# A change to a kernel

A Trainium2 kernel in raw Bass. Each change is traced through the code before it is run; then its result is given, and at the end why.

## The inputs

From the reference program:

~~~python
D_MODEL = 2048
BATCH = 1
SEQ = 512
DEPTH = 1
DEC_BATCH = 1
DEC_SEQ = 32
PAST_LEN = 256
CHUNK = 64
EPS = 1e-6
D_CONV = D_MODEL // 2
CONV_WIDTH = 31
CONV_STATE = CONV_WIDTH - 1
N_HEADS = 8
D_HEAD = 64
D_VHEAD = 2 * D_HEAD
D_ATTN = N_HEADS * D_VHEAD
ROPE_THETA = 10000.0
Q_BLOCK = 128
NEG_INF = -1e30
PEER_HEADS = 8
PEER_NKEYS = 128
PEER_EXPERTS = PEER_NKEYS * PEER_NKEYS
PEER_DKEY = 128
PEER_TOPK = 16
PEER_BLOCK = 128
OFF_GLU_A = 0
OFF_GLU_B = OFF_GLU_A + D_CONV
OFF_Q = OFF_GLU_B + D_CONV
OFF_K = OFF_Q + N_HEADS * 2 * D_HEAD
OFF_V = OFF_K + N_HEADS * 2 * D_HEAD
OFF_GATE_C = OFF_V + D_ATTN
OFF_GATE_A = OFF_GATE_C + D_MODEL
D_IN_PROJ = OFF_GATE_A + D_MODEL
kernel_name = "hybrid_conformer_diffattn_peer_stream_step"
_drawn_inputs = setup_inputs
def setup_inputs(seed: int = 0) -> dict:
    key = jax.random.key(seed)
    ks = jax.random.split(key, 32)
    nrm = jax.random.normal
    f = jnp.float32
    L = DEPTH
    return {
        'x_prompt': nrm(ks[0], (BATCH, SEQ, D_MODEL), f),
        'x_sample': nrm(ks[1], (DEC_BATCH, DEC_SEQ, D_MODEL), f),
        'cache_attn_k': nrm(ks[2], (L, DEC_BATCH, PAST_LEN, N_HEADS, 2, D_HEAD), f),
        'cache_attn_v': nrm(ks[3], (L, DEC_BATCH, PAST_LEN, N_HEADS, D_VHEAD), f),
        'state_conv': nrm(ks[4], (L, DEC_BATCH, CONV_STATE, D_CONV), f) * 0.5,
        'norm1_g': 1.0 + 0.02 * nrm(ks[5], (L, D_MODEL), f),
        'w_in': nrm(ks[6], (L, D_MODEL, D_IN_PROJ), f) * D_MODEL ** -0.5,
        'conv_dw_w': nrm(ks[7], (L, CONV_WIDTH, D_CONV), f) * CONV_WIDTH ** -0.5,
        'conv_dw_b': 0.02 * nrm(ks[8], (L, D_CONV), f),
        'conv_ln_g': 1.0 + 0.02 * nrm(ks[9], (L, D_CONV), f),
        'conv_ln_b': 0.02 * nrm(ks[10], (L, D_CONV), f),
        'w_conv_out': nrm(ks[11], (L, D_CONV, D_MODEL), f) * D_CONV ** -0.5,
        'q_norm_g': 1.0 + 0.02 * nrm(ks[12], (L, D_HEAD), f),
        'k_norm_g': 1.0 + 0.02 * nrm(ks[13], (L, D_HEAD), f),
        'lambda_q1': 0.1 * nrm(ks[14], (L, D_HEAD), f),
        'lambda_k1': 0.1 * nrm(ks[15], (L, D_HEAD), f),
        'lambda_q2': 0.1 * nrm(ks[16], (L, D_HEAD), f),
        'lambda_k2': 0.1 * nrm(ks[17], (L, D_HEAD), f),
        'subln_g': 1.0 + 0.02 * nrm(ks[18], (L, D_VHEAD), f),
        'w_attn_out': nrm(ks[19], (L, D_ATTN, D_MODEL), f) * D_ATTN ** -0.5,
        'w_out': nrm(ks[20], (L, D_MODEL, D_MODEL), f) * D_MODEL ** -0.5,
        'norm2_g': 1.0 + 0.02 * nrm(ks[21], (L, D_MODEL), f),
        'peer_wq': nrm(ks[22], (L, D_MODEL, PEER_HEADS * PEER_DKEY), f) * D_MODEL ** -0.5,
        'peer_k1': nrm(ks[23], (L, PEER_NKEYS, PEER_DKEY // 2), f) * (PEER_DKEY // 2) ** -0.5,
        'peer_k2': nrm(ks[24], (L, PEER_NKEYS, PEER_DKEY // 2), f) * (PEER_DKEY // 2) ** -0.5,
        'peer_u': nrm(ks[25], (L, PEER_EXPERTS, D_MODEL), f) * D_MODEL ** -0.5,
        'peer_v': nrm(ks[26], (L, PEER_EXPERTS, D_MODEL), f) * 0.5,
    }
def setup_inputs(seed=0):
    import zlib
    import numpy as np
    out = dict(_drawn_inputs(seed))
    spreads = {}
    factors = {'conv_ln_g': 7.93,
     'conv_ln_b': 8.538,
     'lambda_q1': 3.953,
     'subln_g': 2.691,
     'q_norm_g': 2.923,
     'k_norm_g': 2.78,
     'norm2_g': 2.754}
    for name, (base, spread) in spreads.items():
        noise = np.random.default_rng([zlib.crc32(name.encode()), seed]).standard_normal(out[name].shape)
        drawn = base * np.exp(spread * noise) if base else spread * noise
        out[name] = __import__('jax').numpy.asarray(drawn.astype(out[name].dtype))
    for name, factor in factors.items():
        out[name] = (out[name] * factor).astype(out[name].dtype)
    return out
~~~

## The kernel

This version passes the check below. Parts that the changes do not touch are left out, as marked.

~~~python
import numpy as np
import concourse.bass as bass
from concourse import mybir
from concourse.alu_op_type import AluOpType as ALU
from contextlib import ExitStack
F32 = mybir.dt.float32
F32R = mybir.dt.float32r
U32 = mybir.dt.uint32
ACT = mybir.ActivationFunctionType
AX = mybir.AxisListType
P = 128
TP, TS = 512, 32
T = TP + TS
HT = T // 2
PAST = 256
DM = 2048
NH = 8
DH = 64
KD = DM // P
KC = 8
TAPS = 31
HIST = TAPS - 1
CHUNK = 64
EPS = 1e-6
LAM0 = 0.8 - 0.6
TOPK = 16
NKEY = 128
UNITW = 2048
NZ, NA, NC_, NO, NQ, NU, NV = 72, 8, 8, 16, 8, 128, 128
U_ATT = NZ
U_OUT = NZ + NA + NC_
U_PQ = U_OUT + NO
U_PU = U_PQ + NQ
U_PV = U_PU + NU
UNITS = U_PV + NV
ZPH = 9
QT = TP // P
STEPS = QT + 1
GRP = 8
NGRP = NKEY // GRP
GB = 16
NGB = T // GB
TOPK_UNITS = 6
TT = 5
LN_PIECE = 4
C_COS, C_SIN, C_ID, C_BLK, C_PERM, C_ONES, C_NEG, C_END = np.cumsum([0, TP, TP, P, P, P, P, 64]).tolist()
L_IOTA, L_IOTA16, L_BLK16, L_END = np.cumsum([0, P, 16, P]).tolist()
# ... lines 48 to 51 left out
    def __init__(self, sem):
        self.sem, self.base, self.n, self.trip = sem, 0, 0, None
    def by(self, ins, k=1):
        self.n += k
        return ins.then_inc(self.sem, k)
    def value(self):
        return self.base + self.n
    def loop(self, i, per):
        self.outer = self.base + self.n
        self.base, self.n, self.trip = i * per + self.outer, 0, per
    def endloop(self, rounds):
        assert self.n == self.trip, (self.n, self.trip)
        self.base, self.n = self.outer + rounds * self.trip, 0
def build(nc, w_all, x_t, consts, late, params, lams, keys_t, past_k, past_v, hist,
          y_t, k_t, v_n, cst_p, cst_s):
    ctx = ExitStack()
    with ctx:
# ... lines 69 to 71 left out
            def __init__(self, at, size):
                self.at, self.end = at, at + size
            def take(self, name, shape, dt=F32):
                n = int(np.prod(shape[1:])) * 4
                assert self.at + n <= self.end, (name, self.at + n - self.end)
                t = nc.alloc_sbuf_tensor_at(name, shape, dt, offset=self.at)
                self.at += (n + 31) // 32 * 32
                return t
        BIG = 2 * KD * T * 4
        HALF = BIG // 2
        X0, Y0 = base, base + BIG
# ... lines 83 to 92 left out
        MT = misc.at
        MEND = top
# ... lines 95 to 116 left out
        rs1 = az.take("rs1", [P, T])
        xs = Area(Y0, HALF).take("xs", [P, KD, T])
        a0 = Area(Y0 + HALF, HALF)
        xsq = a0.take("xsq", [P, 2, T])
        xsum = a0.take("xsum", [P, T])
        lam_sb = a0.take("lam_sb", [P, 4, DH])
        am = Area(X0, BIG)
        c_hi = am.take("c_hi", [P, KC, T], F32R)
        c_lo = am.take("c_lo", [P, KC, T], F32R)
# ... lines 126 to 151 left out
        e_t = ag.take("e_t", [P, T])
# ... lines 153 to 156 left out
        late_sb = ag.take("late_sb", [P, L_END])
        GO = ag.at
# ... lines 159 to 169 left out
        ssub = ak.take("ssub", [P, NH * TOPK])
        isel = ak.take("isel", [P, 2, NH * TOPK])
        aw = Area(GO, Y0 + BIG - GO)
        g_st = aw.take("g_st", [P, 2, NKEY, GB])
        oh2 = aw.take("oh2", [P, 8, NKEY], F32R)
        oh1h = aw.take("oh1h", [P, 8, NKEY], F32R)
        oh1l = aw.take("oh1l", [P, 8, NKEY], F32R)
        av = Area(X0, BIG)
        wt_hi = av.take("wt_hi", [P, 2, GRP, T], F32R)
        wt_lo = av.take("wt_lo", [P, 2, GRP, T], F32R)
        avy = Area(Y0, BIG)
        acc = avy.take("acc", [P, KD, T])
        a_st = avy.take("a_st", [P, GRP, T])
        gl_st = avy.take("gl_st", [P, NGB, GRP, GB])
        pair = [ctx.enter_context(nc.psum_tensor(f"pair{i}", [P, 2, 512], F32)) for i in range(2)]
        S = ctx.enter_context(nc.psum_tensor("S", [P, 2, 512], F32))
        TO = ctx.enter_context(nc.psum_tensor("TO", [P, 2, 512], F32))
        PV = [p[:, :, 0:HT] for p in pair]
        SV, TOV = S[:, :, 0:HT], TO[:, :, 0:HT]
        def two(ap):
            return ap.rearrange("p (a b) -> p a b", a=2)
        gate_scr = nc.dram_tensor("gate_scr", (2 * KD, P, T), F32, kind="Internal").ap()
        x2_scr = nc.dram_tensor("x2_scr", (KD, P, T), F32, kind="Internal").ap()
        a_scr = nc.dram_tensor("a_scr", (NKEY, P, T), F32, kind="Internal").ap()
        g_scr = nc.dram_tensor("g_scr", (NGB, P, NKEY, GB), F32, kind="Internal").ap()
        def sem(name):
            return ctx.enter_context(nc.semaphore(name))
        w_loaded = [sem("w_loaded0"), sem("w_loaded1")]
        hi_ready, lo_ready = sem("hi_ready"), sem("lo_ready")
        unit_done = sem("unit_done")
        tile_done = sem("tile_done")
        dve_step, act_step = sem("dve_step"), sem("act_step")
        const_loaded, late_loaded = sem("const_loaded"), sem("late_loaded")
        x_loaded = [sem(f"x_loaded{i}") for i in range(4)]
        xsq_added = sem("xsq_added")
        xhi_ready, xlo_ready, lam_ready, u_zeroed = sem("xhi_ready"), sem("xlo_ready"), sem("lam_ready"), sem("u_zeroed")
        zb_full, z_taken = sem("zb_full"), sem("z_taken")
        sq_ready, stat_ready, std_ready = sem("sq_ready"), sem("stat_ready"), sem("std_ready")
# ... lines 208 to 220 left out
        x2_ready, x2_stored, h2_ready = sem("x2_ready"), [sem("x2_stored0"), sem("x2_stored1")], sem("h2_ready")
# ... lines 222 to 224 left out
        a_stored = [sem("a_stored0"), sem("a_stored1")]
        scores_ready, scores_taken, chosen, chosen_t, chosen_taken = (
            sem("scores_ready"), sem("scores_taken"), sem("chosen"), sem("chosen_t"), sem("chosen_taken"))
        gsum_ready = sem("gsum_ready")
        oh_ready, grp_done, grp_taken = sem("oh_ready"), sem("grp_done"), sem("grp_taken")
        g_stored = [sem("g_stored0"), sem("g_stored1")]
        acc_loaded, al_loaded, gl_loaded, w_prepped = sem("acc_loaded"), sem("al_loaded"), sem("gl_loaded"), sem("w_prepped")
        acc_added, y_stored = sem("acc_added"), sem("y_stored")
        block = ctx.enter_context(nc.Block())
        @block.sync
        def _(sp):
            def load_w(pairno, slot):
                sp.dma_start(raw[:, slot, :], w_all[bass.ds(pairno * 2 + slot, 1)].rearrange("a p n -> p (a n)"))\
                    .then_inc(w_loaded[slot], 16)
            for s in (av_ready, conv_done, cstate_stored, norm_done, v_stored, tr_ready, exp_done, k_stored, sc_ready,
                      o_ready, at_ready, *gate_stored, *a_stored, *g_stored, *x2_stored):
                sp.sem_inc(s, 1)
            for i in range(4):
                sp.dma_start(xs[:, 4 * i:4 * i + 4, :], x_t[:, 4 * i:4 * i + 4, :]).then_inc(x_loaded[i], 16)
                if i in (0, 1):
                    load_w(0, i)
            def z_loads(hp, last):
                for r in range(2):
                    h = hp * 2 + r
                    for i in range(ZPH):
                        n = r * ZPH + i
                        sp.wait_ge(lo_ready, hp * (2 * ZPH) + (n + 1))
                        load_w(hp * ZPH + (n // 2 + 1), n % 2)
                        if i == 1:
                            sp.wait_ge(av_ready, h * STEPS + 1)
                            sp.dma_start(pk[:, :], past_k[bass.ds(h, 1)].rearrange("a p n -> p (a n)"))\
                                .then_inc(past_loaded, 16)
                            sp.wait_ge(cstate_stored, h * 32 + 1)
                            sp.dma_start(pv[:, :, :], past_v[bass.ds(h, 1)].rearrange("a p b n -> p (a b) n"))\
                                .then_inc(past_loaded, 16)
                        if i == 2:
                            sp.wait_ge(conv_done, h + 1)
                            sp.dma_start(u[:, HIST + TP:HIST + TP + HIST],
                                         hist[bass.ds(h, 1)].rearrange("a p n -> p (a n)")).then_inc(hist_loaded, 16)
                        if i == 5:
                            sp.wait_ge(norm_done, h * 3 + 2 + 1)
                            sp.dma_start(k_t[bass.ds(h, 1)].rearrange("a p n -> p (a n)"), kn_t[:, :])\
                                .then_inc(k_stored, 16)
                            sp.wait_ge(v_ready, h + 1)
                            sp.dma_start(v_n[0:TP, bass.ds(h, 1), :].rearrange("(b p) a n -> p b (a n)", p=P), v_tok[:, :, :])\
                                .then_inc(v_stored, 16)
                            sp.dma_start(v_n[TP:T, bass.ds(h, 1), :].rearrange("p a n -> p (a n)"), v_smp[0:TS, :])\
                                .then_inc(v_stored, 16)
                        if i == 7:
                            sp.wait_ge(glu_ready, h + 1)
                            sp.dma_start(cst_p[bass.ds(h, 1)].rearrange("a p n -> p (a n)"), u[:, TP:TP + HIST])\
                                .then_inc(cstate_stored, 16)
                            o = HIST + TP + TS
                            sp.dma_start(cst_s[bass.ds(h, 1)].rearrange("a p n -> p (a n)"), u[:, o:o + HIST])\
                                .then_inc(cstate_stored, 16)
# ... lines 280 to 287 left out
            def merge_loads(v, gate0, tile0):
                for n in range(2):
                    sp.wait_ge(lo_ready, v * 2 + (n + 1 + NZ + tile0 // 2))
                    load_w(v + ((NZ + tile0 // 2) // 2 + 1), n)
                    for k in range(2):
                        ct = v * 4 + (2 * n + k)
                        sp.wait_ge(m_taken, ct + (tile0 + 1))
                        sp.dma_start(gt[:, k, :], gate_scr[bass.ds(ct + gate0, 1)].rearrange("a p n -> p (a n)"))\
                            .then_inc(gt_loaded[k], 16)
# ... lines 297 to 301 left out
            with sp.Fori(0, NO // 2) as v:
                for n in range(2):
                    sp.wait_ge(lo_ready, v * 2 + (n + 1 + U_OUT))
                    load_w(v + (U_OUT // 2 + 1), n)
                    sp.wait_ge(x2_ready, v * 2 + (n + 1))
                    sp.dma_start(xt[:, n, :], x_t[:, bass.ds(v * 2 + n, 1), :].rearrange("p a n -> p (a n)"))\
                        .then_inc(xt_loaded[n], 16)
            sp.wait_ge(unit_done, NZ + NO)
            sp.dma_start(ksb[:, :], keys_t).then_inc(late_loaded, 16)
            sp.dma_start(late_sb[:, :], late).then_inc(late_loaded, 16)
            with sp.Fori(0, (NQ + NU) // 2) as v:
                for n in range(2):
                    sp.wait_ge(lo_ready, v * 2 + (n + 1 + U_PQ))
                    load_w(v + (U_PQ // 2 + 1), n)
            for s in a_stored:
                sp.wait_ge(s, 16 * NU // 2 + 1)
            for s in g_stored:
                sp.wait_ge(s, 16 * NGB // 2 + 1)
            for s in x2_stored:
                sp.wait_ge(s, 16 * KD // 2 + 1)
            sp.wait_ge(oh_ready, NGB * 4)
            sp.wait_ge(grp_done, 2 + NGB * 4)
            def load_ag(g):
                sp.dma_start(a_st[:, :, :], a_scr[bass.ds(g * GRP, GRP)].rearrange("c p n -> p c n")).then_inc(al_loaded, 16)
                sp.dma_start(gl_st[:, :, :, :].rearrange("p b c n -> p b (c n)"),
                             g_scr[:, :, bass.ds(g * GRP, GRP), :].rearrange("b p c n -> p b (c n)"))\
                    .then_inc(gl_loaded, 16)
            load_ag(0)
            sp.dma_start(acc[:, :, :], x2_scr.rearrange("c p n -> p c n")).then_inc(acc_loaded, 16)
            sp.wait_ge(w_prepped, GRP)
            load_ag(1)
            with sp.Fori(0, NGRP - 2) as g:
                for n in range(GRP):
                    sp.wait_ge(lo_ready, g * GRP + (n + 1 + U_PV))
                    load_w(g * (GRP // 2) + (U_PV // 2 + 1 + n // 2), n % 2)
                sp.wait_ge(w_prepped, g * GRP + 2 * GRP)
                load_ag(g + 2)
            for n in range(2 * GRP - 2):
                sp.wait_ge(lo_ready, (NGRP - 2) * GRP + n + 1 + U_PV)
                load_w((NGRP - 2) * (GRP // 2) + U_PV // 2 + 1 + n // 2, n % 2)
            for d in range(KD):
# ... lines 343 to 347 left out
        def _(pool):
            pool.memset(u[:, 0:HIST], 0.0).then_inc(u_zeroed, 1)
            def lo(w, slot):
                pool.wait_ge(hi_ready, w + 1)
                pool.tensor_tensor(w_lo[:, slot, :], raw[:, slot, :], w_hi[:, slot, :].bitcast(F32), ALU.subtract)\
                    .then_inc(lo_ready, 1)
            with pool.Fori(0, U_PU // 2 + 1) as v:
                for n in range(2):
                    lo(v * 2 + n, n)
            pool.wait_ge(rs2_ready, 1)
            with pool.Fori(0, NU // 2) as v:
                for n in range(2):
                    pool.wait_ge(ab_full, v * 2 + (n + 1 + 2))
                    pool.tensor_tensor(ab[:, n, :], ab[:, n, :], rs2[:, :], ALU.mult).then_inc(ab_scaled, 1)
                    lo(v * 2 + (n + U_PU + 2), n)
            with pool.Fori(0, NV // 2 - 1) as v:
# ... lines 364 to 366 left out
        def _(act):
            own = Count(act_step)
            for dst, src in ((cst, consts), (par, params)):
                act.dma_start(dst[:, :], src).then_inc(const_loaded, 16)
            act.dma_start(lam_sb[:, :, :], lams).then_inc(const_loaded, 16)
            act.sem_inc(ab_full, 2)
            def hi(pairno, slot):
                act.wait_ge(w_loaded[slot], pairno * 16 + 16)
                act.activation(w_hi[:, slot, :], raw[:, slot, :], ACT.Copy).then_inc(hi_ready, 1)
            act.wait_ge(const_loaded, 48)
            for k in range(KD):
                act.wait_ge(x_loaded[k // 4], 16)
                if k >= 2:
                    act.wait_ge(xsq_added, k - 1)
                act.activation(xsq[:, k % 2, :], xs[:, k, :], ACT.Square)
                act.activation(h_hi[:, k, :], xs[:, k, :], ACT.Copy, scale=par[:, P_G1 + k:P_G1 + k + 1])\
                    .then_inc(xhi_ready, 1)
                if k in (4, 8):
                    hi(0, k // 4 - 1)
            act.wait_ge(stat_ready, 1)
            act.activation(rs1[:, :], SV, ACT.Sqrt, scale=1.0 / DM, bias=sm[:, S_EPS:S_EPS + 1]).then_inc(std_ready, 1)
            act.wait_ge(lam_ready, 1)
            act.activation(sm[:, S_L + 2:S_L + 4], sm[:, S_L:S_L + 2], ACT.Exp).then_inc(std_ready, 1)
            def std(inv_n):
                act.activation(rstd[:, :], SV, ACT.Sqrt, scale=inv_n, bias=sm[:, S_EPS:S_EPS + 1]).then_inc(std_ready, 1)
# ... lines 392 to 414 left out
            def values_out(h):
                act.wait_ge(vt_ready, h + 1)
                act.wait_ge(v_stored, h * 32 + 1)
                own.by(act.activation(v_tok[:, :, :].rearrange("p b n -> p (b n)"), TO[:, 0, :], ACT.Copy))
                act.activation(v_smp[0:TS, :], TO[0:TS, 1, 0:P], ACT.Copy).then_inc(v_ready, 1)
            def att_exp(g, i):
                pr = TS if i == QT else P
                keys = PAST + TS if i == QT else (i + 1) * P
                act.wait_ge(nmax_ready, g + 1)
                act.wait_ge(tr_ready, g + 1)
                for c in range(2):
                    ins = act.activation(e[0:pr, c, 0:keys], S[0:pr, c, 0:keys], ACT.Exp, scale=DH ** -0.5,
                                         bias=sm[0:pr, S_NM + c:S_NM + c + 1], accum_out=sm[0:pr, S_SUM + c:S_SUM + c + 1])
                    (own.by(ins) if c == 0 else ins.then_inc(exp_done, 1))
            def att_at(g, i):
                act.wait_ge(tr_ready, g + 1 + 1)
                act.wait_ge(av_ready, g + 1)
                if i < QT:
                    act.activation(a_t[:, 0:(i + 1) * P], TO[:, 0, 0:(i + 1) * P], ACT.Copy).then_inc(at_ready, 1)
                else:
                    own.by(act.activation(a_t[:, 0:2 * TS], TO[:, 0, 0:2 * TS], ACT.Copy))
                    act.activation(a_t[0:TS, 2 * TS:3 * TS], TO[0:TS, 0, 2 * TS:3 * TS], ACT.Copy).then_inc(at_ready, 1)
            def att_o(h, g, i):
                w = TS if i == QT else P
                act.wait_ge(av_ready, g + 1 + 1)
                if i == 0:
                    act.wait_ge(norm_done, h * 3 + 1)
                act.activation(oraw[:, i * P:i * P + w], TO[:, 1, 0:w], ACT.Copy).then_inc(o_ready, 1)
                if i == QT:
                    act.wait_ge(o_ready, g + 1 + 1)
                    act.wait_ge(norm_done, h * 3 + 2 + 1)
                    act.activation(sq[:, :], oraw[:, :], ACT.Square).then_inc(sq_ready, 1)
# ... lines 447 to 467 left out
            def merge_hi(v, n, unit0):
                act.wait_ge(tile_done, v * 4 + (2 * n + 2 + 2 * unit0))
                hi(v + ((NZ + unit0) // 2 + 1), n)
# ... lines 471 to 505 left out
            def u_slot(v, n, groups=None):
                m = v * 2 + n
                act.wait_ge(unit_done, m + (1 + NZ + NO + NQ))
                act.activation(two(ab[:, n, :]), PV[n], ACT.Copy).then_inc(ab_full, 1)
                hi(v + (U_PU // 2 + 1), n)
                if groups:
                    groups()
                act.wait_ge(ab_scaled, m + 1)
                act.wait_ge(a_stored[n], v * 16 + 1)
                act.activation(gb[:, n, :], ab[:, n, :], ACT.Gelu).then_inc(gelu_done, 1)
                act.wait_ge(gelu_done, m + 1)
                act.dma_start(a_scr[bass.ds(m, 1)].rearrange("a p n -> p (a n)"), gb[:, n, :]).then_inc(a_stored[n], 16)
            for s in range(TT):
                with act.Fori(0, TOPK_UNITS // 2) as v:
                    for n in range(2):
                        u_slot(v + s * TOPK_UNITS // 2, n)
                w = TS if s == TT - 1 else P
                act.wait_ge(chosen_t, s + 1)
                own.by(act.activation(e_t[:, s * P:s * P + w], S[:, 0, 0:w], ACT.Exp))
                own.by(act.activation(i1_t[:, s * P:s * P + w], S[:, 0, P:P + w], ACT.Copy))
                act.activation(i2_t[:, s * P:s * P + w], S[:, 0, 2 * P:2 * P + w], ACT.Copy).then_inc(chosen_taken, 1)
            banks = [S[:, 0, :], S[:, 1, :], TO[:, 0, :], TO[:, 1, :]]
            act.sem_inc(grp_taken, 4)
            v0 = TT * TOPK_UNITS // 2
            with act.Fori(0, NGB // 2) as v:
                for b in range(2):
                    for n in range(2):
                        def groups():
                            for q in range(2):
                                gg = v * 8 + (4 * b + 2 * n + q)
                                act.wait_ge(grp_done, gg + 3)
                                if n == 0 and q == 0:
                                    act.wait_ge(g_stored[b], v * 16 + 1)
                                t0 = 8 * n + 4 * q
                                act.activation(g_st[:, b, :, t0:t0 + 4].rearrange("p c t -> p t c"),
                                               banks[2 * n + q].rearrange("p (t c) -> p t c", t=4), ACT.Copy)\
                                    .then_inc(grp_taken, 1)
# ... lines 543 to 555 left out
        def _(dve):
            V = nc.vector
            own = Count(dve_step)
            def settle():
                dve.wait_ge(dve_step, own.value())
            own.by(V.memset(sm[:, :], EPS))
            own.by(V.memset(xsum[:, :], 0.0))
            dve.wait_ge(const_loaded, 48)
            for k in range(KD):
                dve.wait_ge(xhi_ready, k + 1)
                settle() if k == 0 else dve.wait_ge(xlo_ready, k)
                V.tensor_tensor(xsum[:, :], xsum[:, :], xsq[:, k % 2, :], ALU.add).then_inc(xsq_added, 1)
                V.scalar_tensor_tensor(h_lo[:, k, :], xs[:, k, :], par[:, P_G1 + k:P_G1 + k + 1],
                                       h_hi[:, k, :].bitcast(F32), ALU.mult, ALU.subtract).then_inc(xlo_ready, 1)
            own.by(V.tensor_scalar(sm[:, S_SUB:S_SUB + 1], par[:, P_SUB:P_SUB + 1], 1.0 - LAM0, None, ALU.mult))
            own.by(V.tensor_tensor(lam_sb[:, 0:2, :], lam_sb[:, 0:2, :], lam_sb[:, 2:4, :], ALU.mult))
            settle()
            V.tensor_reduce(sm[:, S_L:S_L + 2], lam_sb[:, 0:2, :], AX.X, ALU.add).then_inc(lam_ready, 1)
            dve.wait_ge(std_ready, 2)
            own.by(V.reciprocal(rs1[:, :], rs1[:, :]))
# ... lines 576 to 626 left out
            def att_max(g, i):
                pr = TS if i == QT else P
                keys = PAST + TS if i == QT else (i + 1) * P
                dve.wait_ge(sc_ready, g + 1 + 1)
                own.by(V.tensor_reduce(sm[0:pr, S_MX:S_MX + 2], S[0:pr, :, 0:keys], AX.X, ALU.max))
                settle()
                dve.wait_ge(exp_done, g + 1)
                V.tensor_scalar(sm[0:pr, S_NM:S_NM + 2], sm[0:pr, S_MX:S_MX + 2], -(DH ** -0.5), None, ALU.mult)\
                    .then_inc(nmax_ready, 1)
            def att_mix(g, i):
                pr = TS if i == QT else P
                keys = PAST + TS if i == QT else (i + 1) * P
                dve.wait_ge(exp_done, g + 1 + 1)
                own.by(V.reciprocal(sm[0:pr, S_RC:S_RC + 2], sm[0:pr, S_SUM:S_SUM + 2]))
                settle()
                own.by(V.tensor_scalar(e[0:pr, 0, 0:keys], e[0:pr, 0, 0:keys], sm[0:pr, S_RC:S_RC + 1], None, ALU.mult))
                own.by(V.tensor_tensor(sm[0:pr, S_C1:S_C1 + 1], sm[0:pr, S_RC + 1:S_RC + 2], sm[0:pr, S_NLAM:S_NLAM + 1], ALU.mult))
                settle()
                V.scalar_tensor_tensor(e[0:pr, 0, 0:keys], e[0:pr, 1, 0:keys], sm[0:pr, S_C1:S_C1 + 1],
                                       e[0:pr, 0, 0:keys], ALU.mult, ALU.add).then_inc(a_ready, 1)
            def glu(h, j):
                dve.wait_ge(z_taken, h * 7 + 3)
                dve.wait_ge(hist_loaded, h * 16 + 16)
                a, b = zb[:, 1 - j, :], zb[:, j, :]
                own.by(V.scalar_tensor_tensor(u[:, HIST:HIST + TP], b[:, 0:TP], 1.0, a[:, 0:TP], ALU.add, ALU.mult))
                V.scalar_tensor_tensor(u[:, HIST + TP + HIST:], b[:, TP:T], 1.0, a[:, TP:T], ALU.add, ALU.mult)\
                    .then_inc(glu_ready, 1)
# ... lines 654 to 717 left out
            def att_tile(v, n, k):
                ct = v * 4 + (2 * n + k)
                dve.wait_ge(tile_done, ct + 1)
                dve.wait_ge(gt_loaded[k], v * 32 + (16 * n + 16))
                V.scalar_tensor_tensor(two(m1[:, bass.ds(ct, 1), :].rearrange("p a n -> p (a n)")), two(gt[:, k, :]), 1.0,
                                       PV[k], ALU.add, ALU.mult).then_inc(m_taken, 1)
# ... lines 724 to 888 left out
            with dve.Fori(0, NGB // 2) as v:
                for gq in range(8):
                    dve.wait_ge(grp_done, v * 8 + (gq + 1))
                    for q in range(4):
# ... lines 893 to 897 left out
                        ins = V.tensor_scalar(oh1l[:, sl, :], iota, c1, e_t[:, bass.ds(t, 1)], ALU.is_equal, ALU.mult)
                    ins.then_inc(oh_ready, 1)
            def prep(par_, c):
                a = a_st[:, c, :]
                own.by(V.tensor_tensor(a.rearrange("p (b n) -> p b n", n=GB), a.rearrange("p (b n) -> p b n", n=GB),
                                       gl_st[:, :, c, :], ALU.mult))
                settle()
                own.by(V.tensor_copy(wt_hi[:, par_, c, :], a))
                settle()
                V.tensor_tensor(wt_lo[:, par_, c, :], a, wt_hi[:, par_, c, :].bitcast(F32), ALU.subtract).then_inc(w_prepped, 1)
            def add(q, d, k):
                dve.wait_ge(tile_done, q + (2 * KD + 1))
                V.tensor_tensor(two(acc[:, d, :]), PV[k], two(acc[:, d, :]), ALU.add).then_inc(acc_added, 1)
            dve.wait_ge(unit_done, NZ + NO + NQ + NU)
            dve.wait_ge(al_loaded, 16)
            dve.wait_ge(gl_loaded, 16)
            for c in range(GRP):
                prep(0, c)
            dve.wait_ge(acc_loaded, 16)
            def group(g, par_, more):
                for n in range(GRP):
                    for k in range(2):
                        q = g * KD + (2 * n + k)
                        dve.wait_ge(acc_added, q + 1)
                        add(q, 2 * n + k, k)
                    if more and 3 <= n < 7:
                        if n == 3:
                            dve.wait_ge(al_loaded, g * 16 + 32)
                            dve.wait_ge(gl_loaded, g * 16 + 32)
                        prep(1 - par_, 2 * (n - 3))
                        prep(1 - par_, 2 * (n - 3) + 1)
# ... lines 929 to 936 left out
        def _(pe):
# ... lines 938 to 955 left out
            neg = cst[0:1, C_NEG:C_NEG + CHUNK]
            def spread(out, m, src, start=True, stop=True):
                for f in range(2):
                    last = mm(out[:, f, 0:HT], m, src[:, f * HT:(f + 1) * HT], start=start, stop=stop)
                return last
            pe.sem_inc(grp_done, 2)
            pe.wait_ge(const_loaded, 48)
            pe.wait_ge(xsq_added, KD)
            spread(S, ones, xsum).then_inc(stat_ready, 1)
            pe.wait_ge(xlo_ready, KD)
            def stats(h, i):
                pe.wait_ge(sq_ready, h * 3 + (i + 1))
                pe.wait_ge(std_ready, h * 3 + (i + 2))
                if i == 2:
                    pe.wait_ge(exp_done, h * STEPS + STEPS + 1)
                spread(S, ones if i == 2 else blk, sq).then_inc(stat_ready, 1)
            def rot(h, i):
                pe.wait_ge(z_taken, h * 7 + (i + 1))
                if i == 0:
                    pe.wait_ge(o_ready, h * STEPS + 1)
                else:
                    pe.wait_ge(rot_taken, h * 2 + i)
                spread(TO, perm, xg).then_inc(rot_ready, 1)
            def values(h, j):
                pe.wait_ge(zb_full, h * ZPH + 5)
                pe.wait_ge(rot_taken, h * 2 + 2)
                for b in range(QT):
                    nc.tensor.transpose(TO[:, 0, b * P:(b + 1) * P], zb[:, j, b * P:(b + 1) * P], ident)
                nc.tensor.transpose(TO[0:TS, 1, 0:P], zb[:, j, TP:T], ident).then_inc(vt_ready, 1)
            def carry(out):
                mm(out, ident, ident[:, 0:2], start=True, stop=True)
# ... lines 987 to 1045 left out
            def order(hooks, i):
                return {4 * q + 3: hooks[(i, q)] for q in range(4) if (i, q) in hooks}
# ... lines 1048 to 1063 left out
            def merge_unit(v, n, unit0, rhs_hi, rhs_lo):
                pe.wait_ge(lo_ready, v * 2 + (n + 1 + NZ + unit0))
                for k in range(2):
                    pe.wait_ge(m_taken, v * 4 + (2 * n + k + 1 + 2 * unit0))
                    product(PV[k], n, KC * k, range(KC), rhs_hi, rhs_lo).then_inc(tile_done, 1)
# ... lines 1069 to 1089 left out
            def rms2():
                pe.wait_ge(osum_ready, 1)
                spread(S, ones, osq).then_inc(ostat_ready, 1)
# ... lines 1093 to 1102 left out
            def u_unit(v, n, hooks=None):
                pe.wait_ge(lo_ready, v * 2 + (n + 1 + U_PU))
                pe.wait_ge(ab_full, v * 2 + (n + 1))
                product(PV[n], n, 0, range(KD), h2_hi, h2_lo, hooks).then_inc(unit_done, 1)
            for tt in range(TT):
                w = TS if tt == TT - 1 else P
                if tt:
                    pe.wait_ge(chosen_taken, tt)
                for s, bank in ((0, S), (1, TO)):
                    d = slice(s * DH, (s + 1) * DH)
                    for h in range(NH):
                        last = mm(bank[0:w, h // 4, (h % 4) * P:(h % 4 + 1) * P], qp[d, h, tt * P:tt * P + w], ksb[d, :],
                                  start=True, stop=True)
                last.then_inc(scores_ready, 1)
                with pe.Fori(0, TOPK_UNITS // 2) as v:
                    for n in range(2):
                        u_unit(v + tt * TOPK_UNITS // 2, n)
                pe.wait_ge(chosen, tt + 1)
                for x, src in enumerate((ssub[:, :], isel[:, 0, :], isel[:, 1, :])):
                    last = nc.tensor.transpose(S[:, 0, x * P:x * P + w], src[0:w, :], ident[0:w, 0:w])
                last.then_inc(chosen_t, 1)
            pe.wait_ge(chosen_taken, TT)
            spread(TO, late_sb[:, L_BLK16:L_BLK16 + P], e_t).then_inc(gsum_ready, 1)
            banks = [S[:, 0, :], S[:, 1, :], TO[:, 0, :], TO[:, 1, :]]
            v0 = TT * TOPK_UNITS // 2
            with pe.Fori(0, NGB // 2) as v:
                for b in range(2):
                    for n in range(2):
                        def gates(q, b=b, n=n):
                            gq = 4 * b + 2 * n + q
                            pe.wait_ge(oh_ready, v * 8 + (gq + 1))
                            pe.wait_ge(grp_taken, v * 8 + (gq + 1))
                            bank = banks[gq % 4]
                            for t in range(4):
                                sl = 4 * (gq % 2) + t
                                mm(bank[:, t * P:(t + 1) * P], oh2[:, sl, :], oh1h[:, sl, :], start=True, stop=False)
                                last = mm(bank[:, t * P:(t + 1) * P], oh2[:, sl, :], oh1l[:, sl, :], start=False, stop=True)
                            last.then_inc(grp_done, 1)
                        u_unit(v * 2 + (v0 + b), n, {3: lambda g=gates: g(0), 11: lambda g=gates: g(1)})
            v1 = v0 + NGB
            with pe.Fori(0, NU // 2 - v1) as v:
                for n in range(2):
                    u_unit(v + v1, n)
            pe.wait_ge(ab_full, 2 + NU)
            with pe.Fori(0, NGRP // 2) as v:
                for b in range(2):
                    pe.wait_ge(w_prepped, v * (2 * GRP) + (b + 1) * GRP)
                    for n in range(GRP):
                        pe.wait_ge(lo_ready, v * (2 * GRP) + (b * GRP + n + 1 + U_PV))
                        for k in range(2):
                            pe.wait_ge(acc_added, v * (2 * KD) + (b * KD + 2 * n + k + 1))
                            last = None
                            for c in range(GRP):
                                o = (c * 2 + k) * P
                                wh, wl = w_hi[:, n % 2, o:o + P], w_lo[:, n % 2, o:o + P]
                                for y, (a, r_) in enumerate(((wh, wt_hi), (wh, wt_lo), (wl, wt_hi))):
                                    for f in range(2):
                                        last = mm(PV[k][:, f, :], a, r_[:, b, c, f * HT:(f + 1) * HT],
                                                  start=(c == 0 and y == 0), stop=(c == GRP - 1 and y == 2))
                            last.then_inc(tile_done, 1)
def _constants():
    half = DH // 2
    inv = (10000.0 ** (-np.arange(half, dtype=np.float32) / half)).astype(np.float32)
    ang = np.arange(TP, dtype=np.float32)[None, :] * np.tile(inv, P // half)[:, None]
    i = np.arange(P)
    blk = (i[:, None] // DH == i[None, :] // DH).astype(np.float32)
    perm = np.zeros((P, P), np.float32)
    for m in range(P):
        if m % DH < half:
            perm[m + half, m] = -1.0
        else:
            perm[m - half, m] = 1.0
    c = np.zeros((P, C_END), np.float32)
    c[:, C_COS:C_COS + TP] = np.cos(ang)
    c[:, C_SIN:C_SIN + TP] = np.sin(ang)
    c[:, C_ID:C_ID + P] = np.eye(P)
    c[:, C_BLK:C_BLK + P] = blk
    c[:, C_PERM:C_PERM + P] = perm
    c[:, C_ONES:C_ONES + P] = 1.0
    c[:, C_NEG:C_NEG + 64] = -1e30
    late = np.zeros((P, L_END), np.float32)
    late[:, L_IOTA:L_IOTA + P] = i[None, :]
    late[:, L_IOTA16:L_IOTA16 + 16] = np.arange(16)[None, :]
    late[:, L_BLK16:L_BLK16 + P] = i[:, None] // TOPK == i[None, :] // TOPK
    return c, late
def _tiles(w):
    k, n = w.shape
    return w.reshape(k // P, P, n // P, P).transpose(2, 1, 0, 3)
def kernel(**inputs):
# ... lines 1192 to 1211 left out
    params = np.concatenate([
# ... lines 1213 to 1215 left out
        np.tile(a["q_norm_g"][0], 2)[:, None], np.tile(a["k_norm_g"][0], 2)[:, None], a["subln_g"][0][:, None]], axis=1)
# ... lines 1217 to 1227 left out
    aps = {k: nc.dram_tensor(k, v.shape, mybir.dt.from_np(v.dtype), kind="ExternalInput").ap() for k, v in arrays.items()}
    aps |= {k: nc.dram_tensor(k, s, F32, kind="ExternalOutput").ap() for k, s in outs.items()}
# ... lines 1230 to 1234 left out
    def state(s):
        return s.reshape(NH * P, HIST).T[None, None]
# ... lines 1237 to 1239 left out
~~~

## The check

Each version is built for the chip and then run in the instruction-level simulator with its race detector on. The run must end, and the outputs must be finite and agree with the reference within bounds. A version can fail by a data race, a semaphore race, a deadlock, NaN or inf, wrong values, a read of memory that it has not written, or a refusal by the build. The simulator fills memory that was never written with NaN and refuses most reads of bytes that still belong to an earlier tile.

## Change 1, to the kernel above

~~~diff
--- before.py
+++ after.py
@@ -40,7 +40,7 @@
 NGRP = NKEY // GRP
 GB = 16
 NGB = T // GB
-TOPK_UNITS = 6
+TOPK_UNITS = 8
 TT = 5
 LN_PIECE = 4
 C_COS, C_SIN, C_ID, C_BLK, C_PERM, C_ONES, C_NEG, C_END = np.cumsum([0, TP, TP, P, P, P, P, 64]).tolist()
@@ -117,9 +117,8 @@
         rs1 = az.take("rs1", [P, T])
         xs = Area(Y0, HALF).take("xs", [P, KD, T])
         a0 = Area(Y0 + HALF, HALF)
-        xsq = a0.take("xsq", [P, 2, T])
-        xsum = a0.take("xsum", [P, T])
-        lam_sb = a0.take("lam_sb", [P, 4, DH])
+        xsq = a0.take("xsq", [P, KD, T])
+        lam_sb = Area(MT, MEND - MT).take("lam_sb", [P, 4, DH])
         am = Area(X0, BIG)
         c_hi = am.take("c_hi", [P, KC, T], F32R)
         c_lo = am.take("c_lo", [P, KC, T], F32R)
@@ -174,13 +173,12 @@
         oh2 = aw.take("oh2", [P, 8, NKEY], F32R)
         oh1h = aw.take("oh1h", [P, 8, NKEY], F32R)
         oh1l = aw.take("oh1l", [P, 8, NKEY], F32R)
-        av = Area(X0, BIG)
-        wt_hi = av.take("wt_hi", [P, 2, GRP, T], F32R)
-        wt_lo = av.take("wt_lo", [P, 2, GRP, T], F32R)
-        avy = Area(Y0, BIG)
-        acc = avy.take("acc", [P, KD, T])
+        avx, avy = Area(X0, BIG), Area(Y0, BIG)
+        acc = avx.take("acc", [P, KD, T])
         a_st = avy.take("a_st", [P, GRP, T])
         gl_st = avy.take("gl_st", [P, NGB, GRP, GB])
+        wt_hi = [a.take(f"wt_hi{i}", [P, GRP, T], F32R) for i, a in enumerate((avy, avx))]
+        wt_lo = [a.take(f"wt_lo{i}", [P, GRP, T], F32R) for i, a in enumerate((avy, avx))]
         pair = [ctx.enter_context(nc.psum_tensor(f"pair{i}", [P, 2, 512], F32)) for i in range(2)]
         S = ctx.enter_context(nc.psum_tensor("S", [P, 2, 512], F32))
         TO = ctx.enter_context(nc.psum_tensor("TO", [P, 2, 512], F32))
@@ -201,7 +199,7 @@
         dve_step, act_step = sem("dve_step"), sem("act_step")
         const_loaded, late_loaded = sem("const_loaded"), sem("late_loaded")
         x_loaded = [sem(f"x_loaded{i}") for i in range(4)]
-        xsq_added = sem("xsq_added")
+        xsq_act, xsq_pool, xsq_dve = sem("xsq_act"), sem("xsq_pool"), sem("xsq_dve")
         xhi_ready, xlo_ready, lam_ready, u_zeroed = sem("xhi_ready"), sem("xlo_ready"), sem("lam_ready"), sem("u_zeroed")
         zb_full, z_taken = sem("zb_full"), sem("z_taken")
         sq_ready, stat_ready, std_ready = sem("sq_ready"), sem("stat_ready"), sem("std_ready")
@@ -228,7 +226,8 @@
         gsum_ready = sem("gsum_ready")
         oh_ready, grp_done, grp_taken = sem("oh_ready"), sem("grp_done"), sem("grp_taken")
         g_stored = [sem("g_stored0"), sem("g_stored1")]
-        acc_loaded, al_loaded, gl_loaded, w_prepped = sem("acc_loaded"), sem("al_loaded"), sem("gl_loaded"), sem("w_prepped")
+        acc_loaded = [sem(f"acc_loaded{i}") for i in range(4)]
+        al_loaded, gl_loaded, w_prepped = sem("al_loaded"), sem("gl_loaded"), sem("w_prepped")
         acc_added, y_stored = sem("acc_added"), sem("y_stored")
         block = ctx.enter_context(nc.Block())
         @block.sync
@@ -241,8 +240,9 @@
                 sp.sem_inc(s, 1)
             for i in range(4):
                 sp.dma_start(xs[:, 4 * i:4 * i + 4, :], x_t[:, 4 * i:4 * i + 4, :]).then_inc(x_loaded[i], 16)
-                if i in (0, 1):
-                    load_w(0, i)
+                if i == 1:
+                    load_w(0, 0)
+            load_w(0, 1)
             def z_loads(hp, last):
                 for r in range(2):
                     h = hp * 2 + r
@@ -309,16 +309,17 @@
             sp.wait_ge(unit_done, NZ + NO)
             sp.dma_start(ksb[:, :], keys_t).then_inc(late_loaded, 16)
             sp.dma_start(late_sb[:, :], late).then_inc(late_loaded, 16)
-            with sp.Fori(0, (NQ + NU) // 2) as v:
-                for n in range(2):
-                    sp.wait_ge(lo_ready, v * 2 + (n + 1 + U_PQ))
-                    load_w(v + (U_PQ // 2 + 1), n)
-            for s in a_stored:
-                sp.wait_ge(s, 16 * NU // 2 + 1)
+            def pq_pu_loads(lo_, hi_):
+                with sp.Fori(lo_, hi_) as v:
+                    for n in range(2):
+                        sp.wait_ge(lo_ready, v * 2 + (n + 1 + U_PQ))
+                        load_w(v + (U_PQ // 2 + 1), n)
+            g_end = (NQ + TT * TOPK_UNITS + 2 * NGB) // 2 + 2
+            pq_pu_loads(0, g_end)
             for s in g_stored:
                 sp.wait_ge(s, 16 * NGB // 2 + 1)
-            for s in x2_stored:
-                sp.wait_ge(s, 16 * KD // 2 + 1)
+            for s in a_stored:
+                sp.wait_ge(s, 16 * GRP // 2 + 1)
             sp.wait_ge(oh_ready, NGB * 4)
             sp.wait_ge(grp_done, 2 + NGB * 4)
             def load_ag(g):
@@ -327,10 +328,27 @@
                              g_scr[:, :, bass.ds(g * GRP, GRP), :].rearrange("b p c n -> p b (c n)"))\
                     .then_inc(gl_loaded, 16)
             load_ag(0)
-            sp.dma_start(acc[:, :, :], x2_scr.rearrange("c p n -> p c n")).then_inc(acc_loaded, 16)
+            pq_pu_loads(g_end, (NQ + NU) // 2)
+            for s in x2_stored:
+                sp.wait_ge(s, 16 * KD // 2 + 1)
             sp.wait_ge(w_prepped, GRP)
+            for s in a_stored:
+                sp.wait_ge(s, 16 * GRP + 1)
             load_ag(1)
-            with sp.Fori(0, NGRP - 2) as g:
+            for n in range(GRP):
+                sp.wait_ge(lo_ready, n + 1 + U_PV)
+                load_w(U_PV // 2 + 1 + n // 2, n % 2)
+                if n == 0:
+                    sp.wait_ge(unit_done, NZ + NO + NQ + NU)
+                if n < 2:
+                    for i in (2 * n, 2 * n + 1):
+                        sp.dma_start(acc[:, 4 * i:4 * i + 4, :], x2_scr[4 * i:4 * i + 4].rearrange("c p n -> p c n"))\
+                            .then_inc(acc_loaded[i], 16)
+            for s in a_stored:
+                sp.wait_ge(s, 16 * NU // 2 + 1)
+            sp.wait_ge(w_prepped, 2 * GRP)
+            load_ag(2)
+            with sp.Fori(1, NGRP - 2) as g:
                 for n in range(GRP):
                     sp.wait_ge(lo_ready, g * GRP + (n + 1 + U_PV))
                     load_w(g * (GRP // 2) + (U_PV // 2 + 1 + n // 2), n % 2)
@@ -351,7 +369,13 @@
                 pool.wait_ge(hi_ready, w + 1)
                 pool.tensor_tensor(w_lo[:, slot, :], raw[:, slot, :], w_hi[:, slot, :].bitcast(F32), ALU.subtract)\
                     .then_inc(lo_ready, 1)
-            with pool.Fori(0, U_PU // 2 + 1) as v:
+            for k in range(1, KD, 2):
+                pool.wait_ge(x_loaded[k // 4], 16)
+                pool.tensor_tensor(xsq[:, k, :], xs[:, k, :], xs[:, k, :], ALU.mult).then_inc(xsq_pool, 1)
+                if k == KD // 2 - 1:
+                    lo(0, 0)
+            lo(1, 1)
+            with pool.Fori(1, U_PU // 2 + 1) as v:
                 for n in range(2):
                     lo(v * 2 + n, n)
             pool.wait_ge(rs2_ready, 1)
@@ -376,13 +400,13 @@
             act.wait_ge(const_loaded, 48)
             for k in range(KD):
                 act.wait_ge(x_loaded[k // 4], 16)
-                if k >= 2:
-                    act.wait_ge(xsq_added, k - 1)
-                act.activation(xsq[:, k % 2, :], xs[:, k, :], ACT.Square)
                 act.activation(h_hi[:, k, :], xs[:, k, :], ACT.Copy, scale=par[:, P_G1 + k:P_G1 + k + 1])\
                     .then_inc(xhi_ready, 1)
-                if k in (4, 8):
-                    hi(0, k // 4 - 1)
+                if k % 4 == 0:
+                    act.activation(xsq[:, k, :], xs[:, k, :], ACT.Square).then_inc(xsq_act, 1)
+                if k == KD // 2 - 1:
+                    hi(0, 0)
+            hi(0, 1)
             act.wait_ge(stat_ready, 1)
             act.activation(rs1[:, :], SV, ACT.Sqrt, scale=1.0 / DM, bias=sm[:, S_EPS:S_EPS + 1]).then_inc(std_ready, 1)
             act.wait_ge(lam_ready, 1)
@@ -516,14 +540,17 @@
                 act.wait_ge(gelu_done, m + 1)
                 act.dma_start(a_scr[bass.ds(m, 1)].rearrange("a p n -> p (a n)"), gb[:, n, :]).then_inc(a_stored[n], 16)
             for s in range(TT):
-                with act.Fori(0, TOPK_UNITS // 2) as v:
+                v_end = (s + 1) * TOPK_UNITS // 2 - 1
+                with act.Fori(0, TOPK_UNITS // 2 - 1) as v:
                     for n in range(2):
                         u_slot(v + s * TOPK_UNITS // 2, n)
+                u_slot(v_end, 0)
                 w = TS if s == TT - 1 else P
                 act.wait_ge(chosen_t, s + 1)
                 own.by(act.activation(e_t[:, s * P:s * P + w], S[:, 0, 0:w], ACT.Exp))
                 own.by(act.activation(i1_t[:, s * P:s * P + w], S[:, 0, P:P + w], ACT.Copy))
                 act.activation(i2_t[:, s * P:s * P + w], S[:, 0, 2 * P:2 * P + w], ACT.Copy).then_inc(chosen_taken, 1)
+                u_slot(v_end, 1)
             banks = [S[:, 0, :], S[:, 1, :], TO[:, 0, :], TO[:, 1, :]]
             act.sem_inc(grp_taken, 4)
             v0 = TT * TOPK_UNITS // 2
@@ -559,12 +586,12 @@
             def settle():
                 dve.wait_ge(dve_step, own.value())
             own.by(V.memset(sm[:, :], EPS))
-            own.by(V.memset(xsum[:, :], 0.0))
             dve.wait_ge(const_loaded, 48)
             for k in range(KD):
+                if k % 4 == 2:
+                    dve.wait_ge(x_loaded[k // 4], 16)
+                    V.tensor_tensor(xsq[:, k, :], xs[:, k, :], xs[:, k, :], ALU.mult).then_inc(xsq_dve, 1)
                 dve.wait_ge(xhi_ready, k + 1)
-                settle() if k == 0 else dve.wait_ge(xlo_ready, k)
-                V.tensor_tensor(xsum[:, :], xsum[:, :], xsq[:, k % 2, :], ALU.add).then_inc(xsq_added, 1)
                 V.scalar_tensor_tensor(h_lo[:, k, :], xs[:, k, :], par[:, P_G1 + k:P_G1 + k + 1],
                                        h_hi[:, k, :].bitcast(F32), ALU.mult, ALU.subtract).then_inc(xlo_ready, 1)
             own.by(V.tensor_scalar(sm[:, S_SUB:S_SUB + 1], par[:, P_SUB:P_SUB + 1], 1.0 - LAM0, None, ALU.mult))
@@ -902,22 +929,23 @@
                 own.by(V.tensor_tensor(a.rearrange("p (b n) -> p b n", n=GB), a.rearrange("p (b n) -> p b n", n=GB),
                                        gl_st[:, :, c, :], ALU.mult))
                 settle()
-                own.by(V.tensor_copy(wt_hi[:, par_, c, :], a))
-                settle()
-                V.tensor_tensor(wt_lo[:, par_, c, :], a, wt_hi[:, par_, c, :].bitcast(F32), ALU.subtract).then_inc(w_prepped, 1)
+                own.by(V.tensor_copy(wt_hi[par_][:, c, :], a))
+                settle()
+                V.tensor_tensor(wt_lo[par_][:, c, :], a, wt_hi[par_][:, c, :].bitcast(F32), ALU.subtract).then_inc(w_prepped, 1)
             def add(q, d, k):
                 dve.wait_ge(tile_done, q + (2 * KD + 1))
                 V.tensor_tensor(two(acc[:, d, :]), PV[k], two(acc[:, d, :]), ALU.add).then_inc(acc_added, 1)
-            dve.wait_ge(unit_done, NZ + NO + NQ + NU)
             dve.wait_ge(al_loaded, 16)
             dve.wait_ge(gl_loaded, 16)
             for c in range(GRP):
                 prep(0, c)
-            dve.wait_ge(acc_loaded, 16)
+            dve.wait_ge(unit_done, NZ + NO + NQ + NU)
             def group(g, par_, more):
                 for n in range(GRP):
                     for k in range(2):
                         q = g * KD + (2 * n + k)
+                        if par_ == 0 and k == 0 and n % 2 == 0:
+                            dve.wait_ge(acc_loaded[n // 2], 16)
                         dve.wait_ge(acc_added, q + 1)
                         add(q, 2 * n + k, k)
                     if more and 3 <= n < 7:
@@ -960,8 +988,13 @@
                 return last
             pe.sem_inc(grp_done, 2)
             pe.wait_ge(const_loaded, 48)
-            pe.wait_ge(xsq_added, KD)
-            spread(S, ones, xsum).then_inc(stat_ready, 1)
+            for k in range(KD):
+                if k % 2:
+                    pe.wait_ge(xsq_pool, k // 2 + 1)
+                else:
+                    pe.wait_ge(xsq_dve if k % 4 else xsq_act, k // 4 + 1)
+                last = spread(S, ones, xsq[:, k, :], start=(k == 0), stop=(k == KD - 1))
+            last.then_inc(stat_ready, 1)
             pe.wait_ge(xlo_ready, KD)
             def stats(h, i):
                 pe.wait_ge(sq_ready, h * 3 + (i + 1))
@@ -1114,31 +1147,36 @@
                         last = mm(bank[0:w, h // 4, (h % 4) * P:(h % 4 + 1) * P], qp[d, h, tt * P:tt * P + w], ksb[d, :],
                                   start=True, stop=True)
                 last.then_inc(scores_ready, 1)
-                with pe.Fori(0, TOPK_UNITS // 2) as v:
+                with pe.Fori(0, TOPK_UNITS // 2 - 1) as v:
                     for n in range(2):
                         u_unit(v + tt * TOPK_UNITS // 2, n)
-                pe.wait_ge(chosen, tt + 1)
-                for x, src in enumerate((ssub[:, :], isel[:, 0, :], isel[:, 1, :])):
-                    last = nc.tensor.transpose(S[:, 0, x * P:x * P + w], src[0:w, :], ident[0:w, 0:w])
-                last.then_inc(chosen_t, 1)
-            pe.wait_ge(chosen_taken, TT)
-            spread(TO, late_sb[:, L_BLK16:L_BLK16 + P], e_t).then_inc(gsum_ready, 1)
+                def choices_t():
+                    pe.wait_ge(chosen, tt + 1)
+                    for x, src in enumerate((ssub[:, :], isel[:, 0, :], isel[:, 1, :])):
+                        last = nc.tensor.transpose(S[:, 0, x * P:x * P + w], src[0:w, :], ident[0:w, 0:w])
+                    last.then_inc(chosen_t, 1)
+                def gate_sums():
+                    pe.wait_ge(chosen_taken, TT)
+                    spread(TO, late_sb[:, L_BLK16:L_BLK16 + P], e_t).then_inc(gsum_ready, 1)
+                v_end = (tt + 1) * TOPK_UNITS // 2 - 1
+                u_unit(v_end, 0)
+                u_unit(v_end, 1, {3: choices_t, 10: gate_sums} if tt == TT - 1 else {3: choices_t})
             banks = [S[:, 0, :], S[:, 1, :], TO[:, 0, :], TO[:, 1, :]]
             v0 = TT * TOPK_UNITS // 2
             with pe.Fori(0, NGB // 2) as v:
                 for b in range(2):
                     for n in range(2):
-                        def gates(q, b=b, n=n):
-                            gq = 4 * b + 2 * n + q
-                            pe.wait_ge(oh_ready, v * 8 + (gq + 1))
-                            pe.wait_ge(grp_taken, v * 8 + (gq + 1))
-                            bank = banks[gq % 4]
-                            for t in range(4):
-                                sl = 4 * (gq % 2) + t
-                                mm(bank[:, t * P:(t + 1) * P], oh2[:, sl, :], oh1h[:, sl, :], start=True, stop=False)
-                                last = mm(bank[:, t * P:(t + 1) * P], oh2[:, sl, :], oh1l[:, sl, :], start=False, stop=True)
-                            last.then_inc(grp_done, 1)
-                        u_unit(v * 2 + (v0 + b), n, {3: lambda g=gates: g(0), 11: lambda g=gates: g(1)})
+                        def gates(x, b=b, n=n):
+                            gq, t = 4 * b + 2 * n + x // 4, x % 4
+                            if t == 0:
+                                pe.wait_ge(oh_ready, v * 8 + (gq + 1))
+                                pe.wait_ge(grp_taken, v * 8 + (gq + 1))
+                            out, sl = banks[gq % 4][:, t * P:(t + 1) * P], 4 * (gq % 2) + t
+                            mm(out, oh2[:, sl, :], oh1h[:, sl, :], start=True, stop=False)
+                            last = mm(out, oh2[:, sl, :], oh1l[:, sl, :], start=False, stop=True)
+                            if t == 3:
+                                last.then_inc(grp_done, 1)
+                        u_unit(v * 2 + (v0 + b), n, {2 * x + 1: (lambda x=x, g=gates: g(x)) for x in range(8)})
             v1 = v0 + NGB
             with pe.Fori(0, NU // 2 - v1) as v:
                 for n in range(2):
@@ -1157,7 +1195,7 @@
                                 wh, wl = w_hi[:, n % 2, o:o + P], w_lo[:, n % 2, o:o + P]
                                 for y, (a, r_) in enumerate(((wh, wt_hi), (wh, wt_lo), (wl, wt_hi))):
                                     for f in range(2):
-                                        last = mm(PV[k][:, f, :], a, r_[:, b, c, f * HT:(f + 1) * HT],
+                                        last = mm(PV[k][:, f, :], a, r_[b][:, c, f * HT:(f + 1) * HT],
                                                   start=(c == 0 and y == 0), stop=(c == GRP - 1 and y == 2))
                             last.then_inc(tile_done, 1)
 def _constants():
~~~

### Trace

1. Hunks in order.
- `TOPK_UNITS` 6 to 8: expert units beside each top-k tile.
- `xsq` grows to [P, KD, T]; `xsum` goes; `lam_sb` moves to `MT`.
- `acc` moves to X0; `wt_hi`/`wt_lo` become lists, parity 0 in Y, parity 1 in X.
- `xsq_added` becomes `xsq_act`, `xsq_pool`, `xsq_dve`; `acc_loaded` becomes four semaphores.
- SP: later first weight loads; `pq_pu_loads` split at `g_end`; `load_ag(0)`, `load_ag(1)` earlier; `acc` in four DMAs.
- Pool, ACT, DVE: squares shared; the `settle()` at k == 0 goes.
- ACT, PE: last unit pair of each top-k tile peeled; transposes and gate sums become hooks.
- DVE: `prep(0, c)` precedes the `unit_done` wait. PE: 16-step sum of squares into `S`; list indexing of `wt`.

2. Space. BIG = 2*16*544*4 = 69632, HALF = 34816. `xsq` is 16*544*4 = 34816, exactly HALF. Y: `a_st` 17408, `gl_st` 34*8*16*4 = 17408, `wt_hi0` and `wt_lo0` 17408 each, total 69632. X: `acc` 34816 plus two of 17408, total 69632. Each asserted area fits to the byte. `lam_sb` needs 1024 bytes at `MT`; the tensors sharing that place are in left-out lines.

3. Square counts. ACT does k = 0, 4, 8, 12 and PE waits `xsq_act` 1 to 4. DVE does 2, 6, 10, 14 and PE waits `xsq_dve` 1 to 4. Pool does eight odd k and PE waits `k // 2 + 1`, 1 to 8. Every slice has one writer and one wait. Each half of `S` is its own bank, with start at k = 0 and stop at k = 15, so neither half clears the other's bits.

4. First weights. ACT does `hi(0, 0)` at k = 7 and `hi(0, 1)` after the loop; Pool does `lo(0, 0)` at its k = 7, then `lo(1, 1)`, then the Fori from 1. `hi_ready` needs 1, 2, 3... and `lo_ready` rises once per unit. Slot 0 is loaded after x chunk 1, with no wait in front of it, so ACT cannot stall for ever.

5. Does removing `settle()` expose `sm`? ACT reads `sm[:, S_EPS]` after `stat_ready`. The memset precedes the DVE squares on one queue, which the Trainium skill's TensorE page calls strict FIFO; its vector page warns that same-engine read-after-write still needs a wait, but here the reader is ACT, behind `xsq_dve` and then PE. The printed code uses the same shape: `v_ready` on the second of two ACT writes covers both stores.
Left over is a write after a write: the memset of all `sm`, then `tensor_scalar` into `sm[:, S_SUB:S_SUB + 1]`, with no DVE wait on `dve_step` between. Both are writes from one in-order pipe, with over twenty DVE instructions and waits for the x loads and ACT between them. The later reduce into `S_L` sits behind `settle()` at three. This is a small residual risk, not a shown fault.

6. Early users of the enlarged `xsq` or the moved `lam_sb`? `u` is zeroed at once, and `pk`/`pv` are loaded once `lo_ready` reaches 2, which does not wait for PE's last read of `xsq` nor DVE's read of `lam_sb`. Their addresses are in left-out lines, so an overlap cannot be shown. ACT writes `rs1` only after `stat_ready`, hence after all `xsq` reads.

7. Unit arithmetic. Top-k uses 5*8 = 40 units, gates 17*4 = 68, so `v0` = 20, `v1` = 54, and 10 tail pairs remain: 40 + 68 + 20 = 128. ACT uses the same `v0`; `v_end` is 3, 7, ..., 19, following loops of three pairs.

8. Peeled pair as a cycle? PE, in unit (v_end, 1), reaches hook 3 and waits `chosen`. ACT has done slot (v_end, 0) and waits `chosen_t`; PE supplies it from the hook without needing that unit's own evacuation. ACT then raises `chosen_taken`; for the last tile hook 10 waits for 5 and gets it. Weights and `lo_ready` for this unit depend on the unit two earlier. No cycle. The transposes write `S` while the open product is in `PV[1]`, another bank. Next scores still wait `chosen_taken`.

9. Gates. Hooks at 1, 3, ..., 15 give x = 0 to 7: `gq` advances at x = 4, waits come at t = 0, `grp_done` at t = 3. Each 128-column group opens and closes before the next start in its bank, and PV matmuls are in other banks. The lambdas bind x and g, and the defaults of `gates` bind b and n. `product` is left out, but printed `order` already uses index 15.

10. SP split. `g_end` = (8 + 40 + 68)//2 + 2 = 60, total 68. The first part loads relative pairs 1 to 60, reaching PU unit 113; the last gate unit is 107 and its slot prepares 109. All gate stores can therefore finish before SP waits for them. The rest, pairs 61 to 68, ends at the first PV pair. Its last wait is `lo_ready` U_PV, reached from Pool's U loop.

11. Partial waits on `a_stored`: could later stores fill them? 65 means the initial 1 plus four stores per slot, eight units. ACT waits `a_stored[n]` >= `v * 16 + 1` before refilling `gb`, so one store per slot is in flight and 65 cannot be met early. 129 covers units 0 to 15 for `load_ag(1)`; the full 1025 precedes `load_ag(2)`.

12. Early writes in Y. `load_ag(0)` and `prep(0)` run while U units continue. SP waits `g_stored`, `oh_ready` 136 and `grp_done` 138, so `g_st`, the one-hots and gate reads are finished. DVE is then ordered by `al_loaded` and `gl_loaded`. `rs2`, `ab` and `gb` are still in use; their takes are left out, and nothing printed puts them in Y.

13. X writes. `h2` is read to the last U unit. SP waits `unit_done` NZ+NO+NQ+NU before each `acc` DMA and DVE waits it before `prep(1, ...)`. The four `acc_loaded` waits come at n = 0, 2, 4, 6, for d = 0, 4, 8, 12.

14. Staging reuse. `load_ag(1)` waits `w_prepped` 8; `load_ag(2)` waits 16; Fori g = 1 waits 24 before `load_ag(3)`; g = 13 loads group 15. Prep of group 1 needs group-0 adds to n = 6, whose weights SP loads before it waits for 16. Parity 0 is rewritten in group 1, after all group-0 `tile_done` values were met.

15. Forecast: no printed line yields a fault. The riskiest new access is the early Y write of `a_st`, `gl_st` and `wt_hi0`, closed on printed readers by the `grp_done` and `g_stored` waits. If it fails, a data race from hidden placement (`lam_sb`, `xsq`, `rs2`) or the unsettled `sm` write is likeliest; a pass is more probable.

Verdict before the run: it passes the check (chance of passing: 69 in 100).

### Result

The version failed with a data race.

~~~text
RaceCondition: Single-core race (core 0)
WRITE(small_54) without proper synchronization with prior op WRITE(small_54) which is DVE instruction #1, but this WRITE is only synchronized with DVE instructions through #0.
Prior Instruction I-2406 : DVE Memset out=[dt.float32@small_54_set:[[18, 128], [1, 18]]] mode=Const constant=897988541  update:S[dve_step]++1
Current Instruction I-2448 : DVE TensorScalarPtr out=[dt.float32@small_54_set+2:[[18, 128], [1, 1]]] in=[dt.float32@params_sb_53_set+306:[[307, 128], [1, 1]], 0.7999999999999999] op0=AluOpType.mult reverse0=False op1=AluOpType.bypass reverse1=False apply_transpose=False is_tensor_scalar_addr=False is_scalar_tensor_tensor=False is_tensor_tensor_scan=False negate_second_output=False  update:S[dve_step]++1
~~~

## Trying a fix

Step 5 names this write after a write. DVE #1 is `V.memset(sm[:, :], EPS)`, `small_54`; I-2448 writes `small_54` at +2, `S_SUB`. "Through #0" shows that no earlier wait covers #1. Its `settle()` at k == 0 must return; placed before the loop it also precedes every `xsq_dve` signal.

~~~diff
--- before.py
+++ after.py
@@ -588,4 +588,5 @@
             own.by(V.memset(sm[:, :], EPS))
             dve.wait_ge(const_loaded, 48)
+            settle()
             for k in range(KD):
                 if k % 4 == 2:
~~~

With the `xsum` memset gone, `own.value()` is 1 here, so `settle()` waits for exactly the `sm` memset. The next `dve_step` increment is issued after that wait, so no count is disturbed and no deadlock arises. No space changes. The remaining risk is a second fault that this one hid: the moved `lam_sb` or the full-size `xsq` against tensors placed in left-out lines, or the early writes in Y. The printed waits close the latter, so a pass is likelier. Chance of passing: 80 in 100.

The patched version passed the check.

The pass confirms that waiting for the `sm` memset removes the reported race, and no second fault showed in the check; the patched version was not run on a chip. The patch cures the fault and gives up only the overlap of that memset with DVE's first square and `h_lo` work. "must return" is too strong: a `settle()` directly before the `S_SUB` write would also order the pair.

## Why change 1 failed

The deciding rule comes from the message: a second DVE write of the same bytes needs a wait or an explicit drain covering the first, and queue order does not count. In the kernel before the change, the deleted line waited for `dve_step` at 2, after the memsets of `sm` and `xsum`, so it covered both.

The Trainium skill's VectorE page says one intervening DVE op removes the measured stale read after a write, so an overtaken memset on a chip is unlikely. That is an inference from a read after a write, and this pair is two writes.

The trace in hindsight. Step 5 reached the exact pair and dismissed it: "both are writes from one in-order pipe, with over twenty DVE instructions", "a small residual risk, not a shown fault". It assumed that FIFO issue and distance order two writes for the check, although it had just cited the page's warning about same-engine dependences. The remaining waits before the second write depend on DMAs and ACT work that never waits for the memset. The count is also off: four squares and sixteen `h_lo` writes make exactly 20, not over twenty.

Step 15's "no printed line yields a fault" was therefore false; it weighed this certain pair beside unseen placements and forecast a pass. The pair has no dependence on schedule or on a left-out line.

To carry over. When a change deletes a same-engine wait, list every earlier read and write which that wait also covered, and look for a later conflicting read or write of the same bytes on that engine that no other wait or explicit drain orders. FIFO order and distance do not satisfy this race detector for such a pair on DVE.
